# A change to a kernel

A Trainium2 kernel in raw Bass. Each change is traced through the code before it is run; then its result is given, and at the end why.

## The inputs

From the reference program:

~~~python
D_MODEL = 1024
BATCH = 1
SEQ = 128
DEPTH = 1
DEC_BATCH = 1
DEC_SEQ = 1024
PAST_LEN = 128
GRID_W = 64
D_MIX = D_MODEL
HEAD_DIM = 64
ATTN_WIDTH = D_MIX // 2
HYENA_WIDTH = D_MIX - ATTN_WIDTH
N_HEADS = ATTN_WIDTH // HEAD_DIM
N_KV_HEADS = 2
GQA_GROUP = N_HEADS // N_KV_HEADS
HY_GROUP_DIM = 64
HY_GROUPS = HYENA_WIDTH // HY_GROUP_DIM
ROPE_THETA = 10000.0
ROPE_FREQS = HEAD_DIM // 4
Q_BLOCK = 128
HY_ORDER = 2
HY_SHORT = 3
HY_DIRS = 2
HY_BANDS = 16
HY_POS_DIM = 1 + 2 * HY_BANDS
HY_FILTER_HIDDEN = 64
HY_DECAY_MIN = 3.0
HY_DECAY_MAX = 15.0
N_GROUPS = 4
EXPERTS_PER_GROUP = 8
N_EXPERTS = N_GROUPS * EXPERTS_PER_GROUP
TOP_K_INNER = 2
EXPERT_FF = D_MODEL // 4
Q_DIM = N_HEADS * HEAD_DIM
KV_DIM = N_KV_HEADS * HEAD_DIM
IN_WIDTH = Q_DIM + 2 * KV_DIM + (HY_ORDER + 1) * HYENA_WIDTH
DEEPNORM_ALPHA = (2.0 * DEPTH) ** 0.25
DEEPNORM_BETA = (8.0 * DEPTH) ** -0.25
EPS = 1e-6
kernel_name = 'hybrid_gqa_hyena_hmoe_diffusion_step'
~~~

The reference program's inputs, by name, type and shape:

~~~text
x_prompt: float32 [1, 128, 1024]
x_sample: float32 [1, 1024, 1024]
c: float32 [1, 1024]
cache_k: float32 [1, 1, 128, 2, 64]
cache_v: float32 [1, 1, 128, 2, 64]
c_ctx: float32 [1024]
w_mod: float32 [1, 1024, 6144]
b_mod: float32 [1, 6144]
w_in: float32 [1, 1024, 2304]
q_gain: float32 [1, 64]
k_gain: float32 [1, 64]
attn_out_gain: float32 [1, 512]
hy_short_w: float32 [1, 3, 1536]
hy_short_b: float32 [1, 1536]
hy_f_w1: float32 [1, 33, 64]
hy_f_b1: float32 [1, 64]
hy_f_w2: float32 [1, 64, 64]
hy_f_b2: float32 [1, 64]
hy_f_w3: float32 [1, 64, 2048]
hy_freq: float32 [1, 64]
hy_decay: float32 [1, 2048]
hy_skip: float32 [1, 2, 512]
hy_out_gain: float32 [1, 512]
w_out: float32 [1, 1024, 1024]
ln1_g: float32 [1, 1024]
ln1_b: float32 [1, 1024]
router_grp_w: float32 [1, 1024, 4]
router_grp_b: float32 [1, 4]
router_exp_w: float32 [1, 1024, 32]
router_exp_b: float32 [1, 32]
exp_w_gate: float32 [1, 32, 1024, 256]
exp_w_up: float32 [1, 32, 1024, 256]
exp_w_down: float32 [1, 32, 256, 1024]
ln2_g: float32 [1, 1024]
ln2_b: float32 [1, 1024]
~~~

## The kernel

This version passes the check below. Parts that the changes do not touch are left out, as marked.

~~~python
from contextlib import ExitStack
import concourse.bass as bass
import numpy as np
from concourse import mybir
ALU = mybir.AluOpType
ACT = mybir.ActivationFunctionType
AX = mybir.AxisListType
F32 = mybir.dt.float32
F32R = mybir.dt.float32r
I32 = mybir.dt.int32
P = 128
D = 1024
KT = D // P
LAT = 1024
CTX = 128
NLAT = LAT // P
NTILE = NLAT + 1
T = LAT + CTX
HEADS, KV, HD = 8, 2, 64
GQA = HEADS // KV
QKVW = (HEADS + 2 * KV) * HD
HW = 512
IN_W = QKVW + 3 * HW
CHUNK = 256
MOD_CHUNKS = 6 * D // CHUNK
COND_CHUNKS = 2 * D // CHUNK
QKV_CHUNKS = QKVW // CHUNK
HY_CHUNKS = 3 * HW // CHUNK
HALF = HW // 2
PASSES = 4
MODS_AFTER = (3, 3, 3, 3, 2, 2)
FEATS = 3 * HW // P
POS = 33
HID = 64
NEXP, EPG, NGRP = 32, 8, 4
FF = 256
ROUTE_W = NGRP + NEXP
MAX_BLOCKS = 50
ALPHA = 2.0 ** 0.25
EPS = 1e-6
NCLS = 9
CCLS = 2
C1, C2, C3 = (float(np.cos(np.pi * m / 8)) for m in (1, 2, 3))
ROUND_MAGIC = 12582912.0
TWO_PI_HI = 6.28125
TWO_PI_LO = float(2 * np.pi - 6.28125)
PI_BELOW = 3.1415925
RSQRT_SEED = float(0x5F3759DF)
BIG = 1e30
WAY_MATS = 3 * NCLS + 2 * CCLS
N_MATS = 2 * WAY_MATS
# ... lines 52 to 65 left out
def position_features():
    cols = []
    for length in (LAT, CTX):
        t = np.arange(length, dtype=np.float64) / length
        ang = 2.0 * np.pi * t[None, :] * np.arange(1, 17)[:, None]
        cols.append(np.concatenate([t[None, :], np.sin(ang), np.cos(ang)], 0))
    return np.ascontiguousarray(np.concatenate(cols, 1).astype(np.float32))
def negative_times():
    t = np.arange(P, dtype=np.float64)[:, None]
    lat = -(t + P * np.arange(NLAT)[None, :]) / LAT
    return np.ascontiguousarray(np.concatenate([lat, -t / CTX], 1).astype(np.float32))
def rotary_tables():
    t = np.arange(LAT)
    inv = 10000.0 ** (-np.arange(16) / 16.0)
    ang = np.stack([(t // 64)[:, None] * inv, (t % 64)[:, None] * inv], 1)
    cos = np.stack([np.cos(ang)] * 2, 2).reshape(LAT, HD)
    sin = np.stack([-np.sin(ang), np.sin(ang)], 2).reshape(LAT, HD)
    both = np.stack([cos, sin], 1).reshape(NLAT, P, 2, HD).transpose(1, 0, 2, 3)
    return np.ascontiguousarray(both.astype(np.float32))
def small_tables():
    eye, one = np.eye(P), np.ones((P, P))
    upper = np.triu(np.ones((P, P)), 1)
    row = np.broadcast_to(np.arange(P), (P, P))
    tok = np.arange(P)[:, None] + P * np.arange(32)[None, :]
    return np.ascontiguousarray(np.concatenate([eye, one, upper, row, tok], 1).astype(np.float32))
class Columns:
    count = 0
    def __init__(self, nc, start, end, dt=F32):
        self.nc, self.at, self.end, self.dt = nc, start, end, dt
    def take(self, width, pattern=None, rows=P, **sizes):
        assert self.at + width <= self.end, (self.at, width, self.end)
        Columns.count += 1
        with ExitStack() as place:
            if self.at:
                place.enter_context(self.nc.sbuf_tensor(f"before{Columns.count}", [P, self.at], F32))
            tensor = place.enter_context(self.nc.sbuf_tensor(f"buffer{Columns.count}", [P, width], self.dt))
        self.at += -(-width // 16) * 16
        ap = tensor[0:rows, :]
        return ap.rearrange(pattern, **sizes) if pattern else ap
def build(nc, I, O):
    ctx = ExitStack()
    with ctx:
        SB_COLS = 53000
        PS = ctx.enter_context(nc.psum_tensor("PS", [P, 8 * 512], F32))
        def bank(b, width=512, rows=P, at=0):
            return PS[0:rows, 512 * b + at:512 * b + at + width]
        def dram(name, shape, dt=F32):
            return nc.dram_tensor(name, shape, dt, kind="Internal").ap()
        mod_d = dram("mod_rows", [2, 6 * D])
        spec_d = dram("filter_spectra", [2, NCLS + CCLS, 2, P, HW])
        h2_d = dram("moe_inputs", [T, D])
        slot_y_d = dram("slot_outputs", [MAX_BLOCKS * P, D])
        sems = {}
        def sem(name):
            if name not in sems:
                sems[name] = ctx.enter_context(nc.semaphore(name))
            return sems[name]
        keep = Columns(nc, 0, 4096)
        tables = keep.take(4 * P + 32)
        ident, ones, upper, row128 = (tables[:, P * i:P * (i + 1)] for i in range(4))
        token_no = tables[:, 4 * P:4 * P + 32]
        ntime = keep.take(NTILE)
        N_COLS = 36 + 12 + 8 + 8 + 16 + 16
        cols = keep.take(N_COLS)
        taps = cols[:, 0:36].rearrange("p (f w) -> p f w", w=3)
        tap_bias = cols[:, 36:48]
        skip_col = cols[:, 48:56].rearrange("p (o c) -> p o c", o=2)
        out_gain = cols[:, 56:64]
        bmod_col = cols[:, 64:80].rearrange("p (s k) -> p s k", s=2)
        cond = cols[:, 80:96].rearrange("p (c k) -> p c k", c=2)
        cond_silu = keep.take(16, "p (k c) -> p k c", c=2)
        mod_col = keep.take(32, "p (c s k) -> p c s k", c=2, s=2)
        qk_gain = keep.take(640)
        route_bias = keep.take(ROUTE_W)
        hid_cols = keep.take(P)
        w1_sb = keep.take(HID)
        col_v = keep.take(8)
        col_q = keep.take(8)
        col_t = keep.take(8)
        col_r = keep.take(16, "p (o i) -> p o i", o=2)
        col_s = keep.take(8)
        tap_s = keep.take(12 * 8, "p (f l w) -> p f l w", l=2, w=4)
        bias_ring = keep.take(CHUNK)
        mod_ring = keep.take(2 * CHUNK, "p (r n) -> p r n", r=2)
        decay_0 = keep.take(HW)
        stat = keep.take(3 * 144, "p (a n) -> p a n", a=3)
        logits = keep.take(NTILE * ROUTE_W, "p (t e) -> p t e", t=NTILE)
        slot_token = keep.take(MAX_BLOCKS).bitcast(I32)
        control = keep.take(64, rows=1).bitcast(I32)
        slot_of = keep.take(2 * NTILE).bitcast(I32)
        mix_w = keep.take(2 * NTILE, "p (c t) -> p c t", c=2)
        bn = keep.take(48)
        token_col = keep.take(2).bitcast(I32)
        MATS0, WR0, TOP0 = 4096, 12032, 27392
        mats = Columns(nc, MATS0, WR0).take(N_MATS * P, "p (m q) -> p m q", q=P)
        U0 = TOP0 + NTILE * QKVW
        low = Columns(nc, MATS0 + WAY_MATS * P, WR0)
        h2T = low.take(T)
        win = low.take(4 * HALF, "p (r c) -> p r c", r=4)
        sq = low.take(2 * HALF, "p (r c) -> p r c", r=2)
        sq_sum = low.take(2 * HALF, "p (l c) -> p l c", l=2)
        spec_out = low.take(3 * HALF, "p (r c) -> p r c", r=3)
        low = Columns(nc, WR0, TOP0)
        wring = low.take(2 * KT * CHUNK, "p (r k n) -> p r k n", r=2, k=KT)
        xT = low.take(KT * T, "p (k t) -> p k t", k=KT)
        w3 = low.take(4 * HW)
        top = Columns(nc, U0, SB_COLS)
        hbuf = top.take(2 * NTILE * HALF, "p (j d c) -> p j d c", j=NTILE, d=2)
        AF_f = top.take(16 * HW, "p (i c) -> p i c", i=16)
        TT_f = top.take(10 * HW, "p (i c) -> p i c", i=10)
        decay = [decay_0, top.take(HW)]
        feats = AF_f[0:POS, 0:3, :].rearrange("p i c -> p (i c)")[:, 0:T]
        h1T = AF_f[0:HID, 3:6, :].rearrange("p i c -> p (i c)")[:, 0:T]
        arg = AF_f[0:HID, 6:9, :].rearrange("p i c -> p (i c)")[:, 0:T]
        turns = AF_f[0:HID, 9:12, :].rearrange("p i c -> p (i c)")[:, 0:T]
        top = Columns(nc, TOP0, SB_COLS)
        qkv = top.take(NTILE * QKVW, "p (t n) -> p t n", t=NTILE)
        U = [top.take(NTILE * HW, "p (t n) -> p t n", t=NTILE) for _ in range(3)]
        TAIL0 = top.at
        uc = top.take(2 * T, "p (r t) -> p r t", r=2)
        rope = Columns(nc, 50560, SB_COLS)
        rot = rope.take(NLAT * 2 * HD, "p (t s d) -> p t s d", t=NLAT, s=2)
        qk_work = rope.take(640)
        swap = rope.take(640)
        low = Columns(nc, WR0, TOP0)
        AF_h = low.take(16 * HW, "p (i c) -> p i c", i=16)
        TT_h = low.take(10 * HW, "p (i c) -> p i c", i=10)
        prod = low.take(4 * HW, "p (i c) -> p i c", i=4)
        tail = Columns(nc, TAIL0, SB_COLS)
        gbuf = tail.take(4 * HW, "p (r i c) -> p r i c", r=2, i=2)
        wbuf = tail.take(4 * HW, "p (r i c) -> p r i c", r=2, i=2)
        low = Columns(nc, MATS0, TOP0, F32R)
        qT = low.take(HEADS * T, "p (h t) -> p h t", h=HEADS)
        kT = low.take(4 * 10 * P, "p (s v t) -> p s v t", s=2, v=KV)
        q_split = low.take(2 * 2 * HEADS * HD, "p (r h s d) -> p r h s d", r=2, h=HEADS, s=2)
        k_split = low.take(2 * 2 * KV * 2 * HD, "p (r s v c d) -> p r s v c d", r=2, s=2, v=KV, c=2)
        low = Columns(nc, low.at, TOP0)
        probs = low.take(2 * NTILE * P, "p (r n) -> p r n", r=2)
        probsT = low.take(2 * NTILE * P, "p (r t n) -> p r t n", r=2, t=NTILE)
        mix_sq = low.take(2 * HW, "p (s c) -> p s c", s=2)
        tail = Columns(nc, TAIL0, SB_COLS)
        attn = tail.take(NTILE * HW, "p (t n) -> p t n", t=NTILE)
        gates = Columns(nc, U0 + NTILE * HW, TAIL0)
# ... lines 209 to 271 left out
        YG, YN = 4, 3
        fin = Columns(nc, U0, TAIL0)
        yg = fin.take(YG * 2 * D, "p (r c n) -> p r c n", r=YG, c=2)
        acc = fin.take(YN * D, "p (r n) -> p r n", r=YN)
        ynorm = Columns(nc, TOP0, TOP0 + YN * D).take(YN * D, "p (r n) -> p r n", r=YN)
        rs = {"spec": [sem(f"spectrum_stored{r}") for r in range(3)]}
        N_ITEMS = 2 * NTILE
        CLS_ORDER = (0, 8, 4, 2, 6, 1, 3, 5, 7)
        PART_OF = {0: 1, 8: 1, 4: 1, 2: 2, 6: 2}
        SPEC_ITEMS = [(part, cls) for cls in (*range(NCLS, NCLS + CCLS), *CLS_ORDER) for part in range(2)]
        SPEC_EARLY, SPEC_MID, N_SPEC = 2 * (CCLS + 3), 2 * (CCLS + 5), len(SPEC_ITEMS)
        SPEC_STORED = [16 * len(range(r, PASSES * N_SPEC, 3)) for r in range(3)]
        def w3_taps(o, half, d):
            at = 2 * HW * d + HW * o + HALF * half
            return w3[:, at:at + HALF]
        def taps_bank(n):
            return bank(2 + n % 2, HALF)
        def spec_bank(m):
            return bank(m % 2, HALF)
        def qkv_bank(m):
            return bank(6 + m % 2, CHUNK)
        def mod_bank(c):
            return bank(6 + c % 2, CHUNK, rows=2) if c < COND_CHUNKS else bank(MOD_PLACE[c], CHUNK, rows=2)
        def mat(cls, kind):
            way, kind = divmod(kind, 3)
            if cls < NCLS:
                return mats[:, WAY_MATS * way + 3 * cls + kind, :]
            return mats[:, WAY_MATS * way + 3 * NCLS + 2 * (cls - NCLS) + kind // 2, :]
        QKV_AT = COND_CHUNKS
        HY_AT = [QKV_AT + QKV_CHUNKS + c + sum(MODS_AFTER[:c]) for c in range(HY_CHUNKS)]
        MOD_AT = [*range(COND_CHUNKS), *(HY_AT[c] + 1 + i for c in range(HY_CHUNKS) for i in range(MODS_AFTER[c]))]
        MOD_PLACE = {COND_CHUNKS + sum(MODS_AFTER[:c]) + i: i for c in range(HY_CHUNKS) for i in range(MODS_AFTER[c])}
        def ring(at):
            return wring[:, at % 2, :, :]
        def ring_count(at):
            return 16 * (at // 2 + 1)
        ATT = [(h, t) for t in range(NTILE) for h in range(HEADS)]
        SQUARE_AT = {8 * t + 9: t for t in range(NLAT)}
        NORM_AT = {8 * t + 10: t for t in range(NLAT)}
        block = ctx.enter_context(nc.Block())
        @block.sync
        def _(sp):
            def load(dst, src, s, **kw):
                return sp.dma_start(dst, src, **kw).then_inc(sem(s), 16)
            def load_decay(o):
                for d in range(2):
                    load(decay[d], I["hy_decay"][2 * HW * d + HW * o:2 * HW * d + HW * (o + 1)].partition_broadcast(P), "decay_loaded")
            w_mod = I["w_mod"].rearrange("(p k) n -> p k n", k=KT)
            w_in = I["w_in"].rearrange("(p k) n -> p k n", k=KT)
            def load_w_mod(c):
                at = MOD_AT[c]
                load(ring(at), w_mod[:, :, CHUNK * c:CHUNK * (c + 1)], f"w_loaded{at % 2}")
            def load_w_in(c, at):
                load(ring(at), w_in[:, :, CHUNK * c:CHUNK * (c + 1)], f"w_loaded{at % 2}")
# ... lines 326 to 336 left out
            for c in range(2, COND_CHUNKS):
                sp.wait_ge(sem("mod_product"), c - 1)
                load_w_mod(c)
            load(mats[:, 0:WAY_MATS, :], I["mats"][:, 0:WAY_MATS, :], "mats_loaded")
            for c in range(2):
                sp.wait_ge(sem("mod_product"), COND_CHUNKS - 1 + c)
                load_w_in(c, QKV_AT + c)
            for r in range(2):
                sp.wait_ge(sem(f"cond_stored{r}"), 16 * (COND_CHUNKS // 2))
            for c in range(2):
                for s in range(2):
# ... lines 348 to 354 left out
            load_decay(1)
            def mods_before(c):
                return COND_CHUNKS + sum(MODS_AFTER[:c])
            sp.wait_ge(sem("qkv_product"), 2 * NTILE)
            load_w_in(QKV_CHUNKS, HY_AT[0])
            sp.wait_ge(sem("tiles_transformed"), 3 * PASSES)
            load(rot, I["rot"], "rot_loaded")
            for c in range(HY_CHUNKS):
                for i in range(MODS_AFTER[c]):
                    m = mods_before(c) + i
                    if i >= 2:
                        sp.wait_ge(sem("mod_product"), m - 1)
                    elif i == 1:
                        sp.wait_ge(sem("feature_product"), 2 * (c + 1))
                    elif c:
                        sp.wait_ge(sem("mod_product"), m)
                    else:
                        sp.wait_ge(sem("qkv_product"), QKV_CHUNKS * NTILE)
                    load_w_mod(m)
                if c + 1 < HY_CHUNKS:
                    sp.wait_ge(sem("mod_product"), mods_before(c + 1) - 1)
                    load_w_in(QKV_CHUNKS + c + 1, HY_AT[c + 1])
            for r in range(3):
                sp.wait_ge(rs["spec"][r], SPEC_STORED[r])
            load(mats[:, WAY_MATS:, :], I["mats"][:, WAY_MATS:, :], "mats_loaded")
            for r in range(2):
                sp.wait_ge(sem(f"mod_stored{r}"), 16 * ((MOD_CHUNKS - COND_CHUNKS) // 2))
            sp.wait_ge(sem("tokens_product"), 3 * FEATS)
            for q in range(2 * (NCLS + CCLS)):
                if q >= 2:
# ... lines 385 to 398 left out
            def load_mod(dst, c, s, name):
                load(dst, mod_d[c, D * s:D * (s + 1)].partition_broadcast(P), name)
# ... lines 401 to 445 left out
        def _(pool):
            scales = 0
            pool.memset(h2T[HID:P, :], 0.0).then_inc(sem("pads_zero"), 1)
            pool.memset(w3[HID:P, :], 0.0).then_inc(sem("pads_zero"), 1)
            pool.wait_ge(sem("pads_zero"), 2)
            added = 0
# ... lines 452 to 461 left out
            for c in range(COND_CHUNKS, MOD_CHUNKS):
                at = CHUNK * c
                pool.dma_start(bias_ring[0:2, :], I["b_mod"][at:at + CHUNK].partition_broadcast(2)).then_inc(sem("bias_loaded"), 16)
                pool.wait_ge(sem("bias_loaded"), 16 * (c - COND_CHUNKS + 1))
                pool.wait_ge(sem("mod_copied"), c + 1)
                piece = mod_ring[0:2, c % 2, :]
                pool.tensor_tensor(piece, piece, bias_ring[0:2, :], ALU.add).then_inc(sem("mod_biased"), 1)
                pool.wait_ge(sem("mod_biased"), c - COND_CHUNKS + 1)
                if 4 * D <= at < 5 * D:
                    scales += 1
                    pool.tensor_scalar(piece, piece, 1.0, None, ALU.add).then_inc(sem("scale_raised"), 1)
                    pool.wait_ge(sem("scale_raised"), scales)
                pool.dma_start(mod_d[:, at:at + CHUNK], piece).then_inc(sem(f"mod_stored{c % 2}"), 16)
            pool.wait_ge(sem("hyena_done"), 1)
            pool.memset(zeros, 0.0).then_inc(sem("zeros_ready"), 1)
# ... lines 477 to 509 left out
            def gather_outputs(t):
                if t >= YG:
                    pool.wait_ge(sem("acc_ready"), t - YG + 1)
                for c in range(2):
                    at = NTILE * c + t
                    pool.indirect_dma_start(
                        out=yg[:, t % YG, c, :], out_offset=None, in_=slot_y_d[:, :],
                        in_offset=bass.IndirectOffsetOnAxis(ap=slot_of[:, at:at + 1], axis=0),
                    ).then_inc(sem(f"yg_loaded{t % YG}"), 16)
# ... lines 519 to 531 left out
        def _(act):
            steps = [0]
            def own(ins):
                steps[0] += 1
                ins.then_inc(sem("act_step"), 1)
                act.wait_ge(sem("act_step"), steps[0])
            def copy_mod(c):
                act.wait_ge(sem("mod_product"), c + 1)
                if c >= COND_CHUNKS + 2:
                    act.wait_ge(sem(f"mod_stored{c % 2}"), 16 * ((c - COND_CHUNKS) // 2))
                elif c >= 2:
                    act.wait_ge(sem(f"cond_stored{c % 2}"), 16 * (c // 2))
                act.copy(mod_ring[0:2, c % 2, :], mod_bank(c)).then_inc(sem("mod_copied"), 1)
                if c < COND_CHUNKS:
                    act.wait_ge(sem("mod_copied"), c + 1)
                    act.dma_start(mod_d[:, CHUNK * c:CHUNK * (c + 1)], mod_ring[0:2, c % 2, :]).then_inc(
                        sem(f"cond_stored{c % 2}"), 16)
            def hidden(layer):
                act.wait_ge(sem("arg_ready"), layer + 1)
                dst = h1T if layer == 0 else h2T[0:HID, :]
                act.activation(dst, arg, ACT.Sin).then_inc(sem("sine_ready"), 1)
            def decays(o):
                act.wait_ge(sem("decay_loaded"), 32 * (o + 1))
                for d in range(2):
                    own(act.activation(decay[d], decay[d], ACT.Abs))
            def window(p, i):
                n, (j, d), half = N_ITEMS * p + i, divmod(i, 2), p % 2
                if n >= 4:
                    act.wait_ge(sem("taps_ready"), n - 3)
                act.activation(win[:, n % 4, :], decay[d][:, HALF * half:HALF * (half + 1)], ACT.Exp,
                               scale=ntime[:, j:j + 1]).then_inc(sem("window_ready"), 1)
            def square(p, i):
# ... lines 564 to 575 left out
            def copy_spectrum(p, i):
                o, half = divmod(p, 2)
                m, (part, cls) = N_SPEC * p + i, SPEC_ITEMS[i]
                act.wait_ge(sem("spectrum_product"), m + 1)
                if m >= 3:
                    act.wait_ge(rs["spec"][m % 3], 16 * (m // 3))
                act.copy(spec_out[:, m % 3, :], spec_bank(m)).then_inc(sem("spectrum_copied"), 1)
                act.wait_ge(sem("spectrum_copied"), m + 1)
                act.dma_start(spec_d[o, cls, part, :, HALF * half:HALF * (half + 1)], spec_out[:, m % 3, :]).then_inc(
                    rs["spec"][m % 3], 16)
            def copy_qkv(m):
                c, t = divmod(m, NTILE)
                act.wait_ge(sem("qkv_product"), m + 1)
                act.copy(qkv[:, t, CHUNK * c:CHUNK * (c + 1)], qkv_bank(m)).then_inc(sem("qkv_copied"), 1)
            act.wait_ge(sem("small_loaded"), 16 * 4)
            act.activation(cond_silu[:, :, :], cond.rearrange("p c k -> p k c"), ACT.Silu).then_inc(sem("cond_ready"), 1)
            hidden(0)
            for c in range(4):
# ... lines 594 to 629 left out
                for i in range(2):
                    window(p + 1, i)
                for i in range(N_ITEMS):
                    if i + 2 < N_ITEMS:
                        window(p + 1, i + 2)
                    square(p + 1, i)
                    if i % 2 == 1 and SPEC_MID + i // 2 < N_SPEC:
                        copy_spectrum(p, SPEC_MID + i // 2)
            def copy_mods(c):
                for i in range(MODS_AFTER[c]):
                    copy_mod(COND_CHUNKS + sum(MODS_AFTER[:c]) + i)
            def square_qk(t):
                if t:
                    act.wait_ge(sem("qk_ready"), t)
                act.activation(qk_work, qkv[:, t, 0:640], ACT.Square).then_inc(sem("qk_squared"), 1)
            act.wait_ge(sem("qkv_copied"), QKV_CHUNKS * NTILE)
            act.wait_ge(sem("tiles_transformed"), 3 * PASSES)
            square_qk(0)
            for f in range(FEATS):
                if 1 <= f < NTILE:
                    square_qk(f)
                for i, tiles in enumerate(((0, 4), (4, 8), (8, 9))):
                    g = 3 * f + i
                    n = tiles[1] - tiles[0]
                    act.wait_ge(sem("tokens_product"), g + 1)
                    act.copy(U[f // 4][:, tiles[0]:tiles[1], P * (f % 4):P * (f % 4 + 1)],
                             bank(6 + g % 2, P * n).rearrange("p (t c) -> p t c", t=n)).then_inc(sem("tokens_copied"), 1)
                if f % 2 == 0:
# ... lines 658 to 676 left out
            def exponent(i):
                h, t = ATT[i]
                n = NTILE * P if t < NLAT else P
                act.wait_ge(sem("max_ready"), i + 1)
                if i >= 2:
                    act.wait_ge(sem("probs_transposed"), i - 1)
                act.activation(probs[:, i % 2, 0:n], PS[:, 0:n], ACT.Exp, bias=nmax[:, i:i + 1], scale=1.0,
                               accum_out=psums[:, i:i + 1]).then_inc(sem("exp_ready"), 1)
            def square_mixers(t):
                act.wait_ge(sem("attn_out"), HEADS * (t + 1))
                if t:
                    act.wait_ge(sem("mix_normed"), t)
                act.activation(mix_sq[:, 0, :], attn[:, t, :], ACT.Square).then_inc(sem("mix_squared"), 1)
                act.activation(mix_sq[:, 1, :], U[0][:, t, :], ACT.Square).then_inc(sem("mix_squared"), 1)
            exponent(0)
            for i in range(len(ATT)):
# ... lines 693 to 697 left out
                if i >= 2:
                    act.wait_ge(sem("attn_product"), i - 1)
                act.copy(probsT[:, i % 2, 0:n, :], bank(3, P * n).rearrange("p (t n) -> p t n", t=n)).then_inc(sem("probsT_a"), 1)
                if i in SQUARE_AT:
                    square_mixers(SQUARE_AT[i])
            square_mixers(NLAT)
            def gain_half(t):
                act.wait_ge(sem("mix_transposed"), t + 1)
                if t >= 2:
                    act.wait_ge(sem("mix_product"), t - 1)
                for k in range(4):
                    ins = act.activation(mixT[:, t % 2, k, :], bank(0, P, at=P * k), ACT.Copy, scale=out_gain[:, k:k + 1])
                ins.then_inc(sem("mixT_a"), 1)
            gain_half(0)
            for step in range(NTILE + 2):
# ... lines 713 to 718 left out
                if t >= 1:
                    act.wait_ge(sem("logit_product"), t)
                act.copy(h2Tt[:, :, :], PS[:, 1024:2048].rearrange("p (k n) -> p k n", k=KT)).then_inc(sem("h2T_ready"), 1)
            act.wait_ge(sem("group_shifted"), 1)
            act.activation(r_exp[:, :, :], r_g[:, :, :], ACT.Exp).then_inc(sem("group_exp"), 1)
# ... lines 724 to 734 left out
            with act.Fori(0, pairs) as i:
# ... lines 736 to 739 left out
                for u in range(2):
                    act.wait_ge(sem("block_done"), 2 * i + u + 3)
                    act.wait_ge(sem(f"slot_y_stored{u}"), 16 * i + 16)
                    act.copy(ybuf[:, u, 0:512], bank((6, 2)[u])).then_inc(sem("y_a"), 1)
                    act.wait_ge(sem("y_a"), 2 * i + u + 3)
                    act.wait_ge(sem("y_d"), 2 * i + u + 3)
                    act.dma_start(slot_y_d[bass.ds(256 * i + P * u, P), :], ybuf[:, u, :]).then_inc(sem(f"slot_y_stored{u}"), 16)
            def normalise(t):
                act.wait_ge(sem("stats_ready"), t + 1)
                if t >= YN:
                    act.wait_ge(sem(f"y_stored{t % YN}"), 16 * (t // YN))
                at = 16 * (t % YN)
                act.activation(ynorm[:, t % YN, :], acc[:, t % YN, :], ACT.Identity, bias=bn[:, at + 15:at + 16],
                               scale=bn[:, at + 14:at + 15]).then_inc(sem("ynorm_ready"), 1)
# ... lines 754 to 763 left out
        def _(pe):
            def mm(out, lhsT, rhs, start=True, stop=True):
                return nc.tensor.matmul(out, lhsT, rhs, start=start, stop=stop)
            def turn(out, in_):
                return nc.tensor.transpose(out, in_, ident)
            def hidden(layer):
                w = w1_sb[0:POS, :] if layer == 0 else hid_cols[0:HID, 0:HID]
                x = feats if layer == 0 else h1T
                if layer:
                    pe.wait_ge(sem("sine_ready"), 1)
                for c in range(3):
                    n = min(512, T - 512 * c)
                    last = mm(bank(c, n, rows=HID), w, x[:, 512 * c:512 * c + n])
                last.then_inc(sem("hidden_product"), 1)
            def modulation(c):
                at = MOD_AT[c]
                pe.wait_ge(sem(f"w_loaded{at % 2}"), ring_count(at))
                if c >= 2:
                    pe.wait_ge(sem("mod_copied"), c - 1)
                for k in range(KT):
                    last = mm(mod_bank(c), cond_silu[:, k, :], ring(at)[:, k, :], k == 0, k == KT - 1)
                last.then_inc(sem("mod_product"), 1)
            def taps(p, i):
                n, (j, d), (o, half) = N_ITEMS * p + i, divmod(i, 2), divmod(p, 2)
                if n >= 2:
                    pe.wait_ge(sem("taps_ready"), n - 1)
                mm(taps_bank(n), h2T[:, P * j:P * (j + 1)], w3_taps(o, half, d)).then_inc(sem("taps_product"), 1)
            def norms(p):
                pe.wait_ge(sem("sq_added"), 16 * (p + 1))
                if p:
                    pe.wait_ge(sem("norms_taken"), p)
                for lc in range(2):
                    for b in range(2):
                        last = mm(bank(4 + b, 1, at=lc), sq_sum[:, lc, P * b:P * (b + 1)], ones[:, 0:1])
                last.then_inc(sem("norm_product"), 1)
            def skip_rows(p):
                pe.wait_ge(sem("skip_scaled"), p + 1)
                for lc in range(2):
                    for b in range(2):
                        last = mm(bank(4 + lc, P, rows=1, at=HALF + P * b), col_s[:, 2 * b + lc:2 * b + lc + 1], ident)
                last.then_inc(sem("skip_row"), 1)
            def spectrum(p, i):
                m, (part, cls) = N_SPEC * p + i, SPEC_ITEMS[i]
                pe.wait_ge(sem("tiles_transformed"), 3 * p + (PART_OF.get(cls, 3) if cls < NCLS else 1))
                if m >= 2:
                    pe.wait_ge(sem("spectrum_copied"), m - 1)
                out, c = spec_bank(m), slice(HALF * part, HALF * (part + 1))
                if cls >= NCLS:
                    last = mm(out, mat(cls, 2 * part), hbuf[:, NLAT, part, :])
                elif cls in (0, 8):
                    last = mm(out, mat(cls, 2 * part), AF_f[:, cls, c])
                elif part == 0:
                    mm(out, mat(cls, 0), AF_f[:, cls, c], True, False)
                    last = mm(out, mat(cls, 1), AF_f[:, 8 + cls, c], False, True)
                else:
                    mm(out, mat(cls, 2), AF_f[:, cls, c], True, False)
                    last = mm(out, mat(cls, 0), AF_f[:, 8 + cls, c], False, True)
                last.then_inc(sem("spectrum_product"), 1)
            def project_qkv(m):
                c, t = divmod(m, NTILE)
                at = QKV_AT + c
                pe.wait_ge(sem(f"w_loaded{at % 2}"), ring_count(at))
                if m >= 2:
                    pe.wait_ge(sem("qkv_copied"), m - 1)
                for k in range(KT):
                    last = mm(qkv_bank(m), xT[:, k, P * t:P * (t + 1)], ring(at)[:, k, :], k == 0, k == KT - 1)
                last.then_inc(sem("qkv_product"), 1)
# ... lines 831 to 844 left out
            skip_rows(0)
            pe.wait_ge(sem("mod_copied"), COND_CHUNKS)
            pe.wait_ge(sem("hT_ready"), 2 * KT)
            pe.wait_ge(sem("mats_loaded"), 16)
# ... lines 849 to 865 left out
                    for i in range(SPEC_MID, N_SPEC):
                        spectrum(p, i)
                    continue
                for i in range(N_ITEMS):
                    taps(p + 1, i)
                    if i % 2 == 1 and SPEC_MID + i // 2 < N_SPEC:
                        spectrum(p, SPEC_MID + i // 2)
            pe.wait_ge(sem("spectrum_copied"), PASSES * N_SPEC)
            pe.wait_ge(sem("qkv_copied"), QKV_CHUNKS * NTILE)
            def to_tokens(f):
                pe.wait_ge(sem("conv_ready"), f + 1)
                for i, tiles in enumerate((range(0, 4), range(4, 8), range(8, 9))):
                    g = 3 * f + i
                    if g >= 2:
                        pe.wait_ge(sem("tokens_copied"), g - 1)
                    for a, t in enumerate(tiles):
                        last = turn(bank(6 + g % 2, P, at=P * a), uc[:, f % 2, P * t:P * (t + 1)])
                    last.then_inc(sem("tokens_product"), 1)
            for f in range(FEATS):
                at = HY_AT[f // 2]
                b = 3 * (f % 2)
                pe.wait_ge(sem(f"w_loaded{at % 2}"), ring_count(at))
                if f >= 2:
                    pe.wait_ge(sem("conv_ready"), f - 1)
                    pe.wait_ge(sem("mod_copied"), COND_CHUNKS + sum(MODS_AFTER[:f // 2]))
                for part, (t0, t1) in enumerate(((0, 512), (512, 1024), (1024, T))):
                    for k in range(KT):
                        last = mm(bank(b + part, t1 - t0), ring(at)[:, k, P * (f % 2):P * (f % 2 + 1)], xT[:, k, t0:t1],
                                  k == 0, k == KT - 1)
                last.then_inc(sem("feature_product"), 1)
                if f:
                    to_tokens(f - 1)
                if f % 2 == 1:
                    pe.wait_ge(sem("conv_ready"), f)
                    first = COND_CHUNKS + sum(MODS_AFTER[:f // 2])
                    for c in range(first, first + MODS_AFTER[f // 2]):
                        modulation(c)
            to_tokens(FEATS - 1)
            pe.wait_ge(sem("mod_copied"), MOD_CHUNKS)
            pe.wait_ge(sem("mats_loaded"), 32)
            def forward(o, idx):
                q = 11 * o + idx
                b = 2 * (q % 2)
                k = CLS_ORDER[idx] if idx < NCLS else idx
                pe.wait_ge(sem("z_transformed"), 3 * o + (PART_OF.get(k, 3) if k < NCLS else 1))
                if q >= 2:
# ... lines 912 to 964 left out
            def scores(i):
                h, t = ATT[i]
                v = h // GQA
                pieces = ((0, 512), (512, 1024), (1024, 1152)) if t < NLAT else ((1152, 1280),)
                if i:
                    pe.wait_ge(sem("exp_ready"), i)
                for s in range(2):
                    for a, (k0, k1) in enumerate(pieces):
                        last = mm(bank(a, k1 - k0), qT[:, h, P * t:P * (t + 1)], kT[:, s, v, k0:k1], s == 0, s == 1)
                last.then_inc(sem("scores_ready"), 1)
            def turn_probs(i):
                n = NTILE if ATT[i][1] < NLAT else 1
                pe.wait_ge(sem("exp_ready"), i + 1)
                if i:
                    pe.wait_ge(sem("probsT_a"), i)
                    pe.wait_ge(sem("probsT_d"), i)
                for k in range(n):
                    last = turn(PS[:, 1536 + P * k:1536 + P * (k + 1)], probs[:, i % 2, P * k:P * (k + 1)])
                last.then_inc(sem("probs_transposed"), 1)
            def values(i):
                h, t = ATT[i]
                pe.wait_ge(sem("probsT_a"), i + 1)
                pe.wait_ge(sem("probsT_d"), i + 1)
                if i >= 2:
                    pe.wait_ge(sem("attn_out"), i - 1)
                tiles = [*range(NLAT), None] if t < NLAT else [NLAT]
                for a, k in enumerate(tiles):
                    v = cache_v if k is None else qkv[:, k, (HEADS + KV) * HD:QKVW]
                    last = mm(bank(6 + i % 2, P), probsT[:, i % 2, a, :], v, a == 0, a == len(tiles) - 1)
                last.then_inc(sem("attn_product"), 1)
# ... lines 995 to 1003 left out
            def turn_mix(t):
                pe.wait_ge(sem("mix_normed"), t + 1)
                if t:
                    pe.wait_ge(sem("mixT_a"), t)
                    pe.wait_ge(sem("mixT_d"), t)
                for k in range(KT):
                    src = (attn if k < 4 else U[0])[:, t, P * (k % 4):P * (k % 4 + 1)]
                    last = turn(bank(k // 4, P, at=P * (k % 4)), src)
                last.then_inc(sem("mix_transposed"), 1)
            def project_mix(t):
                pe.wait_ge(sem("mixT_a"), t + 1)
                pe.wait_ge(sem("mixT_d"), t + 1)
                if t >= 2:
                    pe.wait_ge(sem("resid_ready"), t - 1)
                for c in range(2):
                    for k in range(KT):
                        last = mm(bank(4 + 2 * (t % 2) + c), mixT[:, t % 2, k, :], w_out[:, k, 512 * c:512 * (c + 1)],
                                  k == 0, k == KT - 1)
                last.then_inc(sem("mix_product"), 1)
            def route(t):
                pe.wait_ge(sem("h2_ready"), t + 1)
                if t:
                    pe.wait_ge(sem("logits_ready"), t)
                for k in range(KT):
                    last = turn(bank(2 + k // 4, P, at=P * (k % 4)), h2buf[:, t % 2, P * k:P * (k + 1)])
                last.then_inc(sem("h2T_product"), 1)
                pe.wait_ge(sem("h2T_ready"), t + 1)
                for k in range(KT):
                    last = mm(bank(2, ROUTE_W), h2Tt[:, k, :], route_w[:, k, :], k == 0, k == KT - 1)
                last.then_inc(sem("logit_product"), 1)
# ... lines 1034 to 1083 left out
        def _(dve):
            steps = [0]
            def own(ins):
                steps[0] += 1
                ins.then_inc(sem("dve_step"), 1)
                dve.wait_ge(sem("dve_step"), steps[0])
            counts = {}
            def give(ins, name):
                counts[name] = counts.get(name, 0) + 1
                ins.then_inc(sem(name), 1)
                dve.wait_ge(sem(name), counts[name])
            def tt(out, a, b, op):
                return dve.tensor_tensor(out, a, b, op)
            def add(out, a, b):
                own(tt(out, a, b, ALU.add))
            def sub(out, a, b):
                own(tt(out, a, b, ALU.subtract))
            def scaled(out, a, s):
                own(dve.tensor_scalar(out, a, s, None, ALU.mult))
            def axpy(out, a, s, b, op=ALU.add):
                own(dve.scalar_tensor_tensor(out, a, s, b, ALU.mult, op))
            def rsqrt(out, v, tmp):
                own(dve.tensor_scalar(out.bitcast(I32), v.bitcast(I32), -0.5, RSQRT_SEED, ALU.mult, ALU.add))
                for scale in (1.0, 2.0, 16.0):
                    if out.shape[-1] == 1:
                        own(dve.scalar_tensor_tensor(tmp, out, out, v, ALU.mult, ALU.mult))
                    else:
                        own(tt(tmp, out, out, ALU.mult))
                        own(tt(tmp, tmp, v, ALU.mult))
                    own(dve.scalar_tensor_tensor(out, tmp, -3.0 * scale * scale, out, ALU.add, ALU.mult))
                own(dve.tensor_scalar(out, out, -1.0 / 8192, None, ALU.mult))
# ... lines 1115 to 1225 left out
            def weigh_taps(p):
                for i in range(N_ITEMS):
                    n, (j, d) = N_ITEMS * p + i, divmod(i, 2)
                    if p and i == 16:
                        dve.wait_ge(sem("spectrum_product"), N_SPEC * (p - 1) + 2 * CCLS)
                    dve.wait_ge(sem("taps_product"), n + 1)
                    dve.wait_ge(sem("window_ready"), n + 1)
                    out = tt(hbuf[:, j, d, :], taps_bank(n), win[:, n % 4, :], ALU.mult)
                    if d == 1 and j in (0, NLAT):
                        own(out)
                        out = dve.memset(hbuf[0:1, j, d, :], 0.0)
                    give(out, "taps_ready")
            def normalise_taps(p):
                o, half = divmod(p, 2)
                v, r, tmp = col_v[:, 0:4], col_q[:, 0:4], col_t[:, 0:4]
                dve.wait_ge(sem("norm_product"), p + 1)
                give(dve.tensor_scalar(v.rearrange("p (b l) -> p b l", l=2),
                                       PS[:, 2048:3072].rearrange("p (b c) -> p b c", b=2)[:, :, 0:2], EPS, None, ALU.add), "norms_taken")
                rsqrt(r, v, tmp)
                own(dve.tensor_copy(col_r[:, o, :].rearrange("p (l b) -> p b l", l=2)[:, 2 * half:2 * half + 2, :],
                                    r.rearrange("p (b l) -> p b l", l=2)))
                s = col_s[:, 0:4]
                own(tt(s, v, r, ALU.mult))
                s = s.rearrange("p (b l) -> p b l", l=2)
                give(tt(s, s, skip_col[:, o, 2 * half:2 * half + 2].unsqueeze(2).broadcast_to([P, 2, 2]), ALU.mult), "skip_scaled")
                dve.wait_ge(sem("skip_row"), p + 1)
                own(tt(hbuf[0:1, 0, 0, :], hbuf[0:1, 0, 0, :], bank(4, HALF, rows=1, at=HALF), ALU.add))
                own(tt(hbuf[0:1, NLAT, 0, :], hbuf[0:1, NLAT, 0, :], bank(5, HALF, rows=1, at=HALF), ALU.add))
            def transform_taps(p):
                dve.wait_ge(sem("square_ready"), N_ITEMS * (p + 1))
                if p:
                    dve.wait_ge(sem("spectrum_product"), N_SPEC * p)
                add(hbuf[:, :, 0, :], hbuf[:, :, 0, :], hbuf[:, :, 1, :])
                axpy(hbuf[:, :, 1, :], hbuf[:, :, 1, :], -2.0, hbuf[:, :, 0, :])
                transform_tiles(AF_f, TT_f, hbuf[:, 0:NLAT, :, :].rearrange("p j d c -> p j (d c)"), "tiles_transformed")
            weigh_taps(0)
            dve.wait_ge(sem("mod_col_loaded"), 64)
            own(tt(mod_col, mod_col, bmod_col.unsqueeze(1).broadcast_to([P, 2, 2, KT]), ALU.add))
            give(dve.tensor_scalar(mod_col[:, :, 1, :], mod_col[:, :, 1, :], 1.0, None, ALU.add), "mod_col_ready")
            for p in range(PASSES):
                if p:
                    weigh_taps(p)
                normalise_taps(p)
                transform_taps(p)
            for lc in range(2):
                own(dve.tensor_copy(tap_s[:, 0:4, lc, 0:3], taps[:, 0:4, :]))
                own(dve.tensor_copy(tap_s[:, 0:4, lc, 3], tap_bias[:, 0:4]))
                for o in range(2):
                    f = slice(4 * o + 4, 4 * o + 8)
                    r = col_r[:, o, 4 * lc:4 * lc + 4]
                    own(tt(tap_s[:, f, lc, 0:3], taps[:, f, :], r.unsqueeze(2).broadcast_to([P, 4, 3]), ALU.mult))
                    own(tt(tap_s[:, f, lc, 3], tap_bias[:, f], r, ALU.mult))
            dve.wait_ge(sem("spectrum_product"), PASSES * N_SPEC)
            heads = "p (h d) -> p h d"
            quarters = "p (h a s f) -> p h a s f"
            def norm_and_rotate(t):
# ... lines 1282 to 1284 left out
                dve.wait_ge(sem("qk_squared"), t + 1)
                own(dve.tensor_reduce(v, qk_work.rearrange(heads, h=10), AX.X, ALU.add))
                own(dve.tensor_scalar(v, v, 1.0 / HD, EPS, ALU.mult, ALU.add))
                rsqrt(r, v, tmp)
# ... lines 1289 to 1351 left out
            def maximum(i):
                n = NTILE * P if ATT[i][1] < NLAT else P
                dve.wait_ge(sem("scores_ready"), i + 1)
                give(dve.tensor_reduce(nmax[:, i:i + 1], PS[:, 0:n], AX.X, ALU.max, negate=True), "max_ready")
            def weighted(i):
                h, t = ATT[i]
                dve.wait_ge(sem("attn_product"), i + 1)
                own(dve.reciprocal(precip[:, i:i + 1], psums[:, i:i + 1]))
                v = HD * (h // GQA)
                give(dve.tensor_scalar(attn[:, t, HD * h:HD * (h + 1)], bank(6 + i % 2, HD, at=v), precip[:, i:i + 1], None,
                                       ALU.mult), "attn_out")
            def norm_mixers(t):
                v, r, tmp = (stat[:, i, 0:16] for i in range(3))
                dve.wait_ge(sem("mix_squared"), 2 * t + 2)
                own(dve.tensor_reduce(v, mix_sq[:, :, :].rearrange("p s (g d) -> p (s g) d", g=8), AX.X, ALU.add))
                own(dve.tensor_scalar(v, v, 1.0 / HD, EPS, ALU.mult, ALU.add))
                rsqrt(r, v, tmp)
                for src in range(2):
                    x = (attn, U[0])[src][:, t, :].rearrange("p (g d) -> p g d", g=8)
                    ins = tt(x, x, r[:, 8 * src:8 * src + 8].unsqueeze(2).broadcast_to([P, 8, HD]), ALU.mult)
                    own(ins) if src == 0 else give(ins, "mix_normed")
# ... lines 1373 to 1389 left out
            def gain_half(t):
                dve.wait_ge(sem("mix_transposed"), t + 1)
                if t >= 2:
                    dve.wait_ge(sem("mix_product"), t - 1)
                for k in range(4, 8):
                    ins = dve.tensor_scalar(mixT[:, t % 2, k, :], bank(1, P, at=P * (k - 4)), out_gain[:, k:k + 1], None, ALU.mult)
                    own(ins) if k < 7 else give(ins, "mixT_d")
            def moments(x, at=0):
                for c in range(2):
                    own(dve.bn_stats(bn[:, at + 6 * c:at + 6 * c + 6], x[:, 512 * c:512 * (c + 1)]))
                own(dve.bn_aggr(bn[:, at + 12:at + 14], bn[:, at:at + 12]))
                own(dve.tensor_scalar(bn[:, at + 13:at + 14], bn[:, at + 13:at + 14], EPS, None, ALU.add))
                rsqrt(bn[:, at + 14:at + 15], bn[:, at + 13:at + 14], bn[:, at + 15:at + 16])
            def first_norm(t):
                dve.wait_ge(sem("mix_product"), t + 1)
                b = 4 + 2 * (t % 2)
                own(tt(resid, PS[:, 512 * b:512 * (b + 2)], g1[int(t == NLAT)], ALU.mult))
                dve.wait_ge(sem(f"xres_loaded{t % 2}"), 16 * (t // 2 + 1))
                give(dve.scalar_tensor_tensor(resid, xres[:, t % 2, :], ALPHA, resid, ALU.mult, ALU.add), "resid_ready")
                if t:
                    dve.wait_ge(sem("h2_ready"), t)
                moments(resid)
                give(dve.tensor_scalar(xnorm, resid, bn[:, 12:13], bn[:, 14:15], ALU.subtract, ALU.mult), "xnorm_ready")
            def take_logits(t):
                dve.wait_ge(sem("logit_product"), t + 1)
                give(tt(logits[:, t, :], bank(2, ROUTE_W), route_bias, ALU.add), "logits_ready")
# ... lines 1416 to 1424 left out
            def first_largest(out, values, largest, eq, least, n):
                wide = [P, NTILE, n]
                own(tt(eq, values, largest.unsqueeze(2).broadcast_to(wide), ALU.is_equal))
                axpy(eq, eq, -64.0, row128[:, 0:n].unsqueeze(1).broadcast_to(wide))
                own(dve.tensor_reduce(least, eq, AX.X, ALU.min))
                own(tt(out, eq, least.unsqueeze(2).broadcast_to(wide), ALU.is_equal))
# ... lines 1431 to 1504 left out
            with dve.Fori(0, pairs) as i:
                for u in range(2):
                    dve.wait_ge(sem("x_transposed"), 2 * i + u + 3)
                    dve.tensor_copy(xgT[:, u, :, :], PS[:, 1024 * u:1024 * (u + 1)].rearrange("p (k n) -> p k n", k=KT)).then_inc(
                        sem("xT_ready"), 1)
                for u in range(2):
# ... lines 1511 to 1529 left out
def kernel(**inputs):
# ... lines 1531 to 1537 left out
    def columns(v):
        return v.reshape(-1, P).T
# ... lines 1540 to 1563 left out
    I = {k: nc.dram_tensor("in_" + k, list(v.shape), _mybir.dt.from_np(v.dtype), kind="ExternalInput").ap()
         for k, v in arrays.items()}
    shapes = {"ctx": [CTX, D], "lat": [LAT, D], "new_k": [CTX, KV * HD], "new_v": [CTX, KV * HD]}
    O = {k: nc.dram_tensor("out_" + k, s, F32, kind="ExternalOutput").ap() for k, s in shapes.items()}
# ... lines 1568 to 1573 left out
~~~

## The check

Each version is built for the chip and then run in the instruction-level simulator with its race detector on. The run must end, and the outputs must be finite and agree with the reference within bounds. A version can fail by a data race, a semaphore race, a deadlock, NaN or inf, wrong values, a read of memory that it has not written, or a refusal by the build. The simulator fills memory that was never written with NaN and refuses most reads of bytes that still belong to an earlier tile.

## Change 1, to the kernel above

~~~diff
--- before.py
+++ after.py
@@ -105,7 +105,7 @@
 def build(nc, I, O):
     ctx = ExitStack()
     with ctx:
-        SB_COLS = 53000
+        SB_COLS = 53200
         PS = ctx.enter_context(nc.psum_tensor("PS", [P, 8 * 512], F32))
         def bank(b, width=512, rows=P, at=0):
             return PS[0:rows, 512 * b + at:512 * b + at + width]
@@ -140,6 +140,7 @@
         hid_cols = keep.take(P)
         w1_sb = keep.take(HID)
         col_v = keep.take(8)
+        part_sum = keep.take(2)
         col_q = keep.take(8)
         col_t = keep.take(8)
         col_r = keep.take(16, "p (o i) -> p o i", o=2)
@@ -183,7 +184,8 @@
         U = [top.take(NTILE * HW, "p (t n) -> p t n", t=NTILE) for _ in range(3)]
         TAIL0 = top.at
         uc = top.take(2 * T, "p (r t) -> p r t", r=2)
-        rope = Columns(nc, 50560, SB_COLS)
+        cond_wide = Columns(nc, 52928, SB_COLS).take(KT * 32, "p (k m) -> p k m", k=KT)
+        rope = Columns(nc, 50560, 52928)
         rot = rope.take(NLAT * 2 * HD, "p (t s d) -> p t s d", t=NLAT, s=2)
         qk_work = rope.take(640)
         swap = rope.take(640)
@@ -291,7 +293,8 @@
         def qkv_bank(m):
             return bank(6 + m % 2, CHUNK)
         def mod_bank(c):
-            return bank(6 + c % 2, CHUNK, rows=2) if c < COND_CHUNKS else bank(MOD_PLACE[c], CHUNK, rows=2)
+            return bank(6 + c % 2, CHUNK, rows=2) if c < COND_CHUNKS else bank(MOD_PLACE[c], CHUNK, rows=2, at=CHUNK)
+        mod_parts = w3.rearrange("p (r c) -> p r c", r=8)
         def mat(cls, kind):
             way, kind = divmod(kind, 3)
             if cls < NCLS:
@@ -363,16 +366,16 @@
                 for i in range(MODS_AFTER[c]):
                     m = mods_before(c) + i
                     if i >= 2:
-                        sp.wait_ge(sem("mod_product"), m - 1)
+                        sp.wait_ge(sem("parts_product"), m - 1 - COND_CHUNKS)
                     elif i == 1:
                         sp.wait_ge(sem("feature_product"), 2 * (c + 1))
                     elif c:
-                        sp.wait_ge(sem("mod_product"), m)
+                        sp.wait_ge(sem("parts_product"), m - COND_CHUNKS)
                     else:
                         sp.wait_ge(sem("qkv_product"), QKV_CHUNKS * NTILE)
                     load_w_mod(m)
                 if c + 1 < HY_CHUNKS:
-                    sp.wait_ge(sem("mod_product"), mods_before(c + 1) - 1)
+                    sp.wait_ge(sem("parts_product"), mods_before(c + 1) - 1 - COND_CHUNKS)
                     load_w_in(QKV_CHUNKS + c + 1, HY_AT[c + 1])
             for r in range(3):
                 sp.wait_ge(rs["spec"][r], SPEC_STORED[r])
@@ -546,6 +549,11 @@
                     act.wait_ge(sem("mod_copied"), c + 1)
                     act.dma_start(mod_d[:, CHUNK * c:CHUNK * (c + 1)], mod_ring[0:2, c % 2, :]).then_inc(
                         sem(f"cond_stored{c % 2}"), 16)
+            def copy_parts(c):
+                act.wait_ge(sem("parts_product"), c - COND_CHUNKS + 1)
+                if c >= COND_CHUNKS + 4:
+                    act.wait_ge(sem("mod_product"), c - 3)
+                act.copy(mod_parts[:, c % 4, :], bank(MOD_PLACE[c], CHUNK)).then_inc(sem("parts_copied"), 1)
             def hidden(layer):
                 act.wait_ge(sem("arg_ready"), layer + 1)
                 dst = h1T if layer == 0 else h2T[0:HID, :]
@@ -636,8 +644,11 @@
                     if i % 2 == 1 and SPEC_MID + i // 2 < N_SPEC:
                         copy_spectrum(p, SPEC_MID + i // 2)
             def copy_mods(c):
-                for i in range(MODS_AFTER[c]):
-                    copy_mod(COND_CHUNKS + sum(MODS_AFTER[:c]) + i)
+                first = COND_CHUNKS + sum(MODS_AFTER[:c])
+                for m in range(first, first + MODS_AFTER[c]):
+                    copy_parts(m)
+                for m in range(first, first + MODS_AFTER[c]):
+                    copy_mod(m)
             def square_qk(t):
                 if t:
                     act.wait_ge(sem("qk_ready"), t)
@@ -783,6 +794,19 @@
                 for k in range(KT):
                     last = mm(mod_bank(c), cond_silu[:, k, :], ring(at)[:, k, :], k == 0, k == KT - 1)
                 last.then_inc(sem("mod_product"), 1)
+            def modulation_parts(c):
+                at = MOD_AT[c]
+                pe.wait_ge(sem(f"w_loaded{at % 2}"), ring_count(at))
+                for half in range(2):
+                    for j in range(4):
+                        k = 2 * j + half
+                        last = nc.tensor.matmul(PS[32 * j:32 * j + 32, 512 * MOD_PLACE[c]:512 * MOD_PLACE[c] + CHUNK],
+                                                cond_wide[:, k, :], ring(at)[:, k, :], start=half == 0, stop=half == 1,
+                                                tile_position=(0, 32 * j))
+                last.then_inc(sem("parts_product"), 1)
+            def sum_parts(c):
+                pe.wait_ge(sem("parts_copied"), c - COND_CHUNKS + 1)
+                mm(mod_bank(c), part_sum, mod_parts[:, c % 4, :]).then_inc(sem("mod_product"), 1)
             def taps(p, i):
                 n, (j, d), (o, half) = N_ITEMS * p + i, divmod(i, 2), divmod(p, 2)
                 if n >= 2:
@@ -872,6 +896,7 @@
                         spectrum(p, SPEC_MID + i // 2)
             pe.wait_ge(sem("spectrum_copied"), PASSES * N_SPEC)
             pe.wait_ge(sem("qkv_copied"), QKV_CHUNKS * NTILE)
+            pe.wait_ge(sem("cond_wide_ready"), 1)
             def to_tokens(f):
                 pe.wait_ge(sem("conv_ready"), f + 1)
                 for i, tiles in enumerate((range(0, 4), range(4, 8), range(8, 9))):
@@ -899,7 +924,9 @@
                     pe.wait_ge(sem("conv_ready"), f)
                     first = COND_CHUNKS + sum(MODS_AFTER[:f // 2])
                     for c in range(first, first + MODS_AFTER[f // 2]):
-                        modulation(c)
+                        modulation_parts(c)
+                    for c in range(first, first + MODS_AFTER[f // 2]):
+                        sum_parts(c)
             to_tokens(FEATS - 1)
             pe.wait_ge(sem("mod_copied"), MOD_CHUNKS)
             pe.wait_ge(sem("mats_loaded"), 32)
@@ -1267,6 +1294,9 @@
                     weigh_taps(p)
                 normalise_taps(p)
                 transform_taps(p)
+            own(dve.tensor_reduce(part_sum, ident.rearrange("p (j m) -> p m j", j=4)[:, 0:2, :], AX.X, ALU.add))
+            own(dve.memset(cond_wide, 0.0))
+            give(dve.tensor_copy(cond_wide[:, :, 0:2], cond_silu), "cond_wide_ready")
             for lc in range(2):
                 own(dve.tensor_copy(tap_s[:, 0:4, lc, 0:3], taps[:, 0:4, :]))
                 own(dve.tensor_copy(tap_s[:, 0:4, lc, 3], tap_bias[:, 0:4]))
~~~

### Trace

1. The diff, hunk by hunk.
   - `SB_COLS` goes from 53000 to 53200.
   - `part_sum` (2 columns, padded to 16) joins `keep`.
   - `cond_wide` (8 x 32) sits at column 52928, and `rope` now ends there.
   - `mod_bank(c)` for c >= 8 moves to columns 256..511 of banks 0..2. `mod_parts` is a view of `w3` as 8 x 256, of which slots 0..3 are used.
   - SP: three waits move from `mod_product` to `parts_product`.
   - ACT: `copy_parts` is added, and `copy_mods` runs all part copies, then all `copy_mod`.
   - PE: `modulation_parts` and `sum_parts` replace `modulation` for c >= 8, with a wait on `cond_wide_ready`.
   - DVE: builds `part_sum` and `cond_wide`.

2. Space in `keep`. The padded widths run: tables 544, ntime 560, cols 656, cond_silu 672, mod_col 704, qk_gain 1344, route_bias 1392, hid_cols 1520, w1_sb 1584, col_v 1600, part_sum 1616, col_q/col_t/col_r/col_s 1680, tap_s 1776, bias_ring 2032, mod_ring 2544, decay_0 3056, stat 3488, logits 3824, slot_token 3888, control 3952, slot_of 3984, mix_w 4016, bn 4064, token_col 4080. This is below 4096, so the assertion in `take` holds.

3. Space at the top. `cond_wide` ends at 52928 + 256 = 53184 columns, or 212736 bytes. The Trainium skill's SBUF page leaves 224 KiB - 16 KiB, about 212,800 bytes, so only about 100 bytes remain. `rope` holds 50560 + 1024 + 640 + 640 = 52864 <= 52928. It fits, narrowly.

4. Does another live buffer share 52928..53184? `decay[1]` ends at 34304 + 4608 + 8192 + 5120 + 512 = 52736. `uc` ends at 50432, `wbuf` at 52224 and `attn` at 52736. Lines 209 to 271 are left out, so any later tenant there cannot be read. Nothing printed overlaps.

5. Is `w3` free when `mod_parts` is written? `w3` occupies 25344..27392. Its last reader is `taps(3, i)` on PE. ACT writes after `act.wait_ge(sem("parts_product"), c - COND_CHUNKS + 1)`, and PE issues those products after its taps and completes matmuls in order. The next printed tenant is `prod`, at 12032 + 8192 + 5120 = 25344, the same columns. PE passes `mod_copied` 24, which follows every `sum_parts`, before the forward products. The last token turns also come after all sums on PE. The lines that write `prod` are left out; nothing printed touches it earlier.

6. Values of `part_sum`. `ident.rearrange("p (j m) -> p m j", j=4)[:, 0:2, :]` is [128, 2, 4]. Reducing over j gives 1 exactly when p = 32j + m with m in {0, 1}. `cond_wide` is zeroed under `own`, then columns 0 and 1 take `cond_silu`, also [128, 8, 2]. Hence partition 32j + m holds condition m's sum for k = 2j and 2j + 1, and `part_sum` as lhsT adds the four j. All eight k are covered once.

7. Are the DVE sources ordered? `cond_silu` is written by ACT before the condition products. DVE passed `mod_col_loaded` 64, whose loads follow `cond_stored`, which follows `mod_product`. `ident` was an operand of PE's `skip_rows`, and DVE waited on `skip_row`. The load itself is awaited in unprinted lines. `give(..., "cond_wide_ready")` comes after two `own` waits, so PE's `pe.wait_ge(sem("cond_wide_ready"), 1)` covers both tensors.

8. Could the accumulate flags destroy partial sums? For one bank, half 0 issues j = 0..3 with start, and half 1 issues j = 0..3 without. The outputs are partitions 32j..32j+31. The skill's PSUM page limits a start's clearing to the bank and the quadrants written, so j = 1 leaves j = 0's bits alone. Half 1 therefore adds. All four use row position 0, so the row-tile collision does not arise, and different column tiles may share a bank. Column 32j matches the output's start partition, and row 0 matches the operands' start. 32 weight columns fill the quadrant, so `copy_parts` reads 128 written partitions. The operands are plain F32; the skill does not say column tiling excludes them.

9. Bank hazards in group 0 (c = 8, 9, 10, banks 0, 1, 2). Before it, `pe.wait_ge(sem("conv_ready"), f)` with f = 1 shows feature 0's banks 0..2 consumed; feature 1 uses 3..5 and the token turns use 6 and 7. ACT may copy bank 0 while PE writes bank 1. `sum_parts(8)` writes bank 0 columns 256..511 only after `parts_copied` 1, while ACT may be on bank 1. `copy_mod(8)` needs `mod_product` 9 and reads bank 0 as PE writes bank 1. Feature 2 returns to banks 0..2 after `mod_copied` 8 + 3 = 11. The last group, c = 22 and 23, is closed by `mod_copied` 24 before the forward part. No bank has two engines at once.

10. Ring slots for `mod_parts`. c = 12 reuses slot 0 of c = 8 and waits `mod_product` 9, which is `sum_parts(8)`. c = 16 waits 13, `sum_parts(12)`. c = 23 waits 20, `sum_parts(19)`. A group has at most three chunks, so the awaited sum always lies in an earlier group.

11. SP's ring waits. `parts_product` counts from c = 8. For m = 10 (i = 2) the wait is 1, chunk 8's parts, which read the same `wring` slot two places back. For i = 0 with c = 1, m = 11 waits 3, chunk 10, which sits two ring places before it. `load_w_in` for the next chunk waits `mods_before(1) - 1 - 8` = 2, chunk 9, again two places back. At the end, c = 5, i = 0, m = 22 waits 14, chunk 21. After the parts matmuls nothing reads `wring` for that chunk, since `sum_parts` reads `mod_parts`. The replaced waits keep their meaning.

12. Deadlock? In a group PE runs all parts, then all sums. After the group's `conv_ready` wait a part needs only its weights, whose load needs earlier PE work: the qkv products for chunk 8, else earlier parts or features. ACT copies parts in order, letting the sums go, then runs `copy_mod`, which needs sums and Pool's stores of earlier chunks. Pool needs `mod_copied`, in order. The call of `copy_mods` after `if f % 2 == 0:` is left out; after token copy f = 0, PE's next work is group 0, which matches. No cycle appears.

13. Semaphore meaning. `parts_product` and `cond_wide_ready` each have one incrementing engine, as has `parts_copied`. `mod_product` still rises by one per chunk, eight from `modulation` and sixteen from `sum_parts`, so `copy_mod`'s c + 1 stays right. One increment on the last part matmul suffices, since the TensorE page says matmuls complete in program order.

14. Weighing. No printed line yields a fault. The residual risks are the builder's treatment of tile positions with F32 operands, the few spare bytes, and the unprinted users of `prod`. The riskiest new access is the four-quadrant accumulation in one bank, closed by `PS[32 * j:32 * j + 32, ...]` giving each group its own quadrant. The version is expected to pass.

Verdict before the run: it passes the check (chance of passing: 80 in 100).

### Result

The version passed the check. It also gave the right result on a Trainium2 chip.

## Why change 1 passed

A near version failed with a data race:

~~~text
RaceCondition: Single-core race (core 0)
WRITE(buffer30) without proper synchronization with prior op WRITE(buffer28) that updates mats_loaded to 32, but this WRITE only waited on mats_loaded >= 16. The prior op is SDMA packets on HWDGE queue of SP (qSPDynamicHW) engines 0,1,2,3,4,5,6,7,8,9,10,11,12,13,14,15 (#53 on engine 0).
Prior Instruction I-143 :  SP DMACopy wait:S[spectrum_stored2]>=464 out=[dt.float32@buffer28_set+3968:[[7936, 128], [1, 3968]]] in=[dt.float32@in_mats_set+3968:[[7936, 128], [1, 3968]]] queue=qSPDynamicHW mode=Copy oob_is_err=True cce_op=AluOpType.bypass single_packet=False ant_dge_precooked=True  update:S[mats_loaded]+=16
[cut]
~~~

From that version to this one:

~~~diff
--- before.py
+++ after.py
@@ -295,5 +295,5 @@
         def mod_bank(c):
             return bank(6 + c % 2, CHUNK, rows=2) if c < COND_CHUNKS else bank(MOD_PLACE[c], CHUNK, rows=2, at=CHUNK)
-        mod_parts = win.rearrange("p r c -> p (r c)").rearrange("p (r c) -> p r c", r=4)
+        mod_parts = w3.rearrange("p (r c) -> p r c", r=8)
         def mat(cls, kind):
             way, kind = divmod(kind, 3)
~~~

It most easily breaks in where the part sums are kept. `mod_parts = w3.rearrange("p (r c) -> p r c", r=8)` puts them at columns 25344..27392; the four slots in use end at 26368. By then `w3` has no reader left: its taps products precede `parts_product` on the in-order PE.

The near version used `win`. By the `take` calls `mats` is buffer28, 4096..12032, and `win` is buffer30, at 9216..10240. So `win` lies inside the upper half, from 8064, which SP refills with `load(mats[:, WAY_MATS:, :], ...)`. That load is held by the `rs["spec"]` counts, which protect `win` as the window buffer only, and by SP's own earlier waits. The last of these, `feature_product` 12, follows PE's wait for `mod_copied` 22, so it covers the part copies up to chunk 21. Nothing orders the load with `copy_parts` of the last group, chunks 22 and 23. The message says so: the load raises `mats_loaded` to 32, while the write to buffer30 had only waited for 16. The writing instruction is cut off; it is likely the `act.copy` in `copy_parts`. `w3` lies outside that load.

The deciding rule is from the code and message: an SP DMA's write and another engine's write to the same bytes need a wait between them. In the PSUM the parts hold because each start clears only its own quadrant, as the Trainium skill's PSUM page states.

The trace in hindsight. The forecast was right. Step 5 decided it: it put `w3` at 25344..27392 and followed its last reader and the next tenant `prod`. It did not set the new buffer against the later `mats` refill at 8064..12032, the hazard that the near version met; its columns exclude it all the same. Steps 8 and 10 also hold: four quadrants with their own starts, and slot reuse four chunks apart behind `mod_product`. Steps 4, 5, 7 and 12 leaned in part on left-out lines. The result settles step 14's doubts: tile positions with F32 operands, the few spare bytes and the unprinted users of `prod`; the chip run also gave the right result.

To carry over. When a change gives a retired SBUF buffer a new use, work out its columns and check every later DMA into that range, such as a table refill, for a wait that covers the new writer and not only the old one.
